# A change to a kernel

A Trainium2 kernel in raw Bass. Each change is traced through the code before it is run; then its result is given, and at the end why.

## The inputs

From the reference program:

~~~python
D_MODEL = 2048
BATCH = 1
SEQ = 256
DEPTH = 1
N_MEM = 256
BRANCH_W = 1024
N_BRANCH = 3
CHUNK = 128
SG_GROUPS = 8
SG_GROUP_W = BRANCH_W // SG_GROUPS
SSM_GROUP_W = 16
SSM_GROUPS = BRANCH_W // SSM_GROUP_W
SSM_STATE = 64
XA_HEADS = 4
XA_HEAD_DIM = BRANCH_W // XA_HEADS
N_IN = 7 * BRANCH_W + N_BRANCH * D_MODEL
EPS = 1e-6
DT_MIN = 1e-3
DT_MAX = 1e-1
EIG_CLIP = 1e-4
N_MIXERS = 2
GRID_W = 64
N_HEADS = 16
HEAD_DIM = D_MODEL // N_HEADS
WIN_H_MAX = 8
WIN_W = 16
CONV_WIDTH = 31
D_FF = 4 * D_MODEL
N_CONV_LAYERS = (DEPTH + N_MIXERS - 1) // N_MIXERS
N_NA_LAYERS = DEPTH // N_MIXERS
NORM_EPS = 1e-5
_drawn_inputs = setup_inputs
def setup_inputs(seed=0):
    out = dict(first_inputs(seed))
    for name, value in second_inputs(seed + 1).items():
        if name != "x":
            out[name + "_2"] = value
    return out
def setup_inputs(seed=0):
    import zlib
    import numpy as np
    out = dict(_drawn_inputs(seed))
    spreads = {}
    factors = {'mem_norm_g': 8.0,
     'sg_ln_g': 18.998,
     'sg_ln_b': 64.0,
     'ssm_a_re': 64.0,
     'ssm_a_im': 27.88,
     'ssm_log_dt': 28.112,
     'ssm_b_re': 38.296,
     'ssm_b_im': 38.296,
     'ssm_c_re': 37.992,
     'ssm_c_im': 38.536,
     'glu_w': 16.614,
     'glu_b': 64.0,
     'norm_mix_g_2': 6.061,
     'norm_ffn_g_2': 3.997,
     'final_norm_g_2': 7.809,
     'conv_b_pw1_2': 6.134,
     'conv_b_dw_2': 10.161,
     'conv_ln_g_2': 5.571,
     'conv_ln_b_2': 6.591,
     'conv_b_pw2_2': 4.078,
     'sg_b': 3.342}
    for name, (base, spread) in spreads.items():
        noise = np.random.default_rng([zlib.crc32(name.encode()), seed]).standard_normal(out[name].shape)
        drawn = base * np.exp(spread * noise) if base else spread * noise
        out[name] = __import__('jax').numpy.asarray(drawn.astype(out[name].dtype))
    for name, factor in factors.items():
        out[name] = (out[name] * factor).astype(out[name].dtype)
    return out
~~~

## The kernel

This version passes the check below. Parts that the changes do not touch are left out, as marked.

~~~python
import math
from contextlib import ExitStack
import numpy as np
import concourse.bass as bass
from concourse import mybir
F32 = mybir.dt.float32
F32R = mybir.dt.float32r
I32 = mybir.dt.int32
ALU = mybir.AluOpType
ACT = mybir.ActivationFunctionType
AX = mybir.AxisListType.X
T = 256
RAW, WN = 7, 4
# ... lines 14 to 17 left out
for _name, _w in (("pre", 16), ("memg", 16), ("post", 16), ("glub", 8), ("d", 8), ("mix", 16), ("ffn", 16),
                  ("fin", 16), ("bpw1", 32), ("bdw", 16), ("lng", 16), ("lnb", 16), ("bpw2", 16),
# ... lines 20 to 23 left out
class Job:
    def __init__(self, stage, t, kind, name, idx, nch):
        self.stage, self.t, self.kind, self.name, self.idx, self.nch = stage, t, kind, name, idx, nch
        self.banks, self.before, self.members = [], [], ()
        self.end = self.half = self.comb = self.evac = self.col = self.grp = 0
        self.tells = False
NEAR_S5 = ("au", "ag", "g0", "b0", "xg", "g2", "b2", "g1", "glu")
def plan():
    steps, jobs = [], []
    counts = {"half": 0, "comb": 0, "evac": 0, "grp": 0}
    held = [None] * 4
    b = 0
    def group(*members):
        nonlocal b
        for j in members:
            nb = 3 if j.stage in NEAR_S5 else 4
            for _ in range(2 if j.kind == "M" else 1):
                j.banks.append(b % nb)
                j.before.append(held[b % nb])
                held[b % nb] = j
                b = b % nb + 1
            if j.kind == "W":
                counts["comb"] += 1
                j.comb = counts["comb"]
# ... lines 48 to 54 stand in the diff
        for i in range(members[0].nch):
            for j in members:
                steps.append((j, i))
                j.end = len(steps)
    def together(stage, name, members, per, kpc):
# ... lines 60 to 63 left out
        for n, j in enumerate(members):
            if n % per == 0:
                bb = b % 4
                b = bb + 1
                j.before.append(held[bb])
            j.banks.append(bb)
            j.col = n % per * 256
            held[bb] = j
            if j.kind == "W":
                counts["comb"] += 1
                j.comb = counts["comb"]
            else:
                counts["evac"] += 1
                j.evac = counts["evac"]
# ... lines 78 to 141 left out
ON_PE = (4, 7, 10, 13, 14, 15)
ON_DVE = [t for t in range(16) if t not in ON_PE]
STEP, JOBS = plan()
NC = len(STEP)
# ... lines 146 to 149 left out
AT = {(j.stage, j.t): j for j in JOBS}
def end(stage, t):
    return AT[stage, t].end
def first(stage, t=0):
# ... lines 154 to 178 left out
    def wait_ge(self, sem, v):
        if self.seen.get(id(sem), 0) < v:
            self.e.wait_ge(sem, v)
            self.seen[id(sem)] = v
    def own(self):
        self.n += 1
        return 1
# ... lines 186 to 189 left out
def taps_plan():
# ... lines 191 to 213 left out
    for c in range(P1, end("gt", 15)):
        for j in ENDED.get(c, ()):
            if j.stage != "gt" or j.t not in ON_DVE:
                continue
            d = ON_DVE.index(j.t)
            while d >= 4 and d - 4 not in done:
                batch(("before", c))
            have = d + 1
        batch(c)
    while lanes or nxt < len(ON_DVE):
        batch("rest")
    return at
# ... lines 226 to 232 stand in the diff
HIGH_POST = range(POST + 3, POST + 11)
LN2 = P1_END
LAST_PAD = end("gt", 15)
HIGH_LN = range(LN2 + 4, LN2 + 10)
# ... lines 237 to 239 left out
def _build(nc, a, out, ctx):
    def sem(name):
        return ctx.enter_context(nc.semaphore(name))
# ... lines 243 to 247 left out
    o_raw, o_wh = 0, RAW * 4 * K1
    o_H = (RAW + WN) * 4 * K1
# ... lines 250 to 256 left out
    raw = at("raw", o_raw, RAW * CH).rearrange("p (s n) -> p s n", s=RAW)
    wl = at("wl", o_raw, RAW * CH, F32R).rearrange("p (s n) -> p s n", s=RAW)
# ... lines 259 to 266 left out
    Mf = tiles("Mf", o_M, 16)
# ... lines 268 to 304 left out
    F1 = tiles("F1", o_YB, 16)
    fold = [tiles(f"fold{i}", o_F + (8 + 4 * i) * K1, 4) for i in range(2)]
    wide = [at(f"wide{i}", o_F + i * 1152, 288) for i in range(6)]
    shifted = [at(f"shifted{i}", o_YA + i * 4 * 284 * 4, 4 * 284).rearrange("p (g x) -> p g x", g=4) for i in range(6)]
    xt = at("xt", o_M, 4096).rearrange("p (h n) -> p h n", h=2)
    finB = at("finB", o_YB, 2048)
    unseen = [at(f"unseen{h}", o_F + (20 + 2 * h) * K1, 512) for h in range(2)]
# ... lines 312 to 317 stand in the diff
    hp0 = HiLo(Yr[:, 0:32, :], 16)
    hp = HiLo(Hr, 16)
    mp = HiLo(Yr[:, 0:32, :], 16)
# ... lines 321 to 335 left out
    mA = keep[0]
    rows_sq = st[:, 18:26].rearrange("p (h g) -> p h g", h=2)
    rows_part, rows_r = st[:, 26:28], st[:, 28:30]
    def cv(name, i=0):
        off = C_OFF[name][0] + i
        return cst[:, off:off + 1]
# ... lines 342 to 351 left out
    s_raw = [sem(f"s_raw{i}") for i in range(RAW)]
# ... lines 353 to 356 left out
    s_v, s_a, s_p = sem("s_v"), sem("s_a"), sem("s_p")
    s_hi, s_low_v, s_low_g, s_mm = sem("s_hi"), sem("s_low_v"), sem("s_low_g"), sem("s_mm")
    s_half, s_comb, s_evac = sem("s_half"), sem("s_comb"), sem("s_evac")
# ... lines 360 to 380 left out
    s_psq, s_f0, s_fsq, s_xsq = sem("s_psq"), sem("s_f0"), sem("s_fsq"), sem("s_xsq")
    s_psum, s_fsum, s_xfp, s_xsum = sem("s_psum"), sem("s_fsum"), sem("s_xfp"), sem("s_xsum")
    s_mx, s_h1h, s_h1l = sem("s_mx"), sem("s_h1h"), sem("s_h1l")
# ... lines 384 to 390 stand in the diff
                                                      sem("s_cph"), sem("s_cpl"))
    s_h2h, s_h2l, s_fq, s_fqs = sem("s_h2h"), sem("s_h2l"), sem("s_fq"), sem("s_fqs")
    s_hm, s_hidh, s_hidl = sem("s_hm"), sem("s_hidh"), sem("s_hidl")
    s_first = sem("s_first")
    s_tx, s_xt, s_oq, s_fin, s_fin_a = sem("s_tx"), sem("s_xt"), sem("s_oq"), sem("s_fin"), sem("s_fin_a")
    def kept(j):
        return None if j.kind == "C" else {"au": scr[2 * j.t % 4], "ag": scr[(2 * j.t + 1) % 4], "g0": scr[j.t % 4], "xg": scr[j.t % 4],
                "g2": scr[j.t % 2], "b2": scr[2 + j.t % 2], "g1": Xf[:, j.t % 16, :], "glu": scr[j.t % 4],
                "bg": scr[j.t % 4], "b1": scr[j.t % 4], "bx": uT[:, j.t % 8, :], "q": qT[:, j.t % 8, :],
                "k": KT[:, j.t % 8, :], "b0": Mf[:, j.t % 16, :], "out": scrB[j.t % 2], "a": scrB[2 * j.t % 8],
                "gt": scrB[(2 * j.t + 1) % 8], "up": scrB[j.t % 8]}[j.stage]
    def done(w, j):
        if j.grp:
            w.wait_ge(s_grp, j.grp)
        else:
            w.wait_ge(s_mm, j.end)
    def of(j):
        return bank[j.banks[0]][:, j.col:j.col + T]
    def slot(t):
        return bank[4 + t % 2][:, 0:T]
    def conv_done(w, ts):
        w.wait_ge(s_conv, sum(t <= max(ts) for t in ON_DVE))
        for t in ON_PE:
            if t in ts:
                w.wait_ge(s_evac, AT["cv", t].evac)
    def sync(e):
        w = Waits(e)
# ... lines 418 to 430 stand in the diff
                    "(g c) x -> c g x", g=4)[:, :, r:r + 284]).then_inc(s_shift[i % 3], 16)
        e.dma_start(cst[:, 0:16], a["cst"][:, 0:16]).then_inc(s_cst0, 16)
        e.dma_start(Xf[:, 0:4, :], a["xT"][:, 0:4, :]).then_inc(s_x[0], 16)
        chunk(0)
        e.dma_start(Xf[:, 4:8, :], a["xT"][:, 4:8, :]).then_inc(s_x[1], 16)
        chunk(1)
        chunk(2)
        e.dma_start(Xf[:, 8:12, :], a["xT"][:, 8:12, :]).then_inc(s_x[2], 16)
        chunk(3)
        e.dma_start(Xf[:, 12:16, :], a["xT"][:, 12:16, :]).then_inc(s_x[3], 16)
        for c in range(4, RAW):
# ... lines 442 to 453 stand in the diff
            if j is not None and j.t in ON_PE and j.t < 14:
                shift(j.t)
            if c in (1, 3, 5, 7):
                i = c // 2
                e.dma_start(Mf[:, 4 * i:4 * i + 4, :], a["memT"][:, 4 * i:4 * i + 4, :]).then_inc(s_mem[i], 16)
# ... lines 459 to 480 left out
    def gpsimd(e):
        w = Waits(e)
        def low(c):
# ... lines 484 to 490 left out
            e.tensor_tensor(wl[:, c % RAW, :], raw[:, c % RAW, :], wh[:, c % WN, :].bitcast(F32),
                            ALU.subtract).then_inc(s_low_g, 1)
# ... lines 493 to 515 left out
        for c in range(1, NC):
# ... lines 517 to 525 left out
            if c == P1 + 10:
                w.wait_ge(s_mx, 16)
                for i in range(6):
                    e.memset(wide[i], 0.0).then_inc(s_zero, 1)
# ... lines 530 to 533 left out
    def scalar(e):
        w = Waits(e)
        def high(c):
            if c in PLAIN:
                return
            w.wait_ge(s_raw[c % RAW], 16 * (c // RAW + 1))
            if c >= WN:
                w.wait_ge(s_mm, c - WN + 1)
            e.activation(wh[:, c % WN, :], raw[:, c % RAW, :], ACT.Copy).then_inc(s_hi, 1)
# ... lines 543 to 545 left out
        def norm_across(n, dst):
            w.wait_ge(s_rb, n)
            e.activation(dst, bank[7][:, 0:T], ACT.Copy, scale=2048.0).then_inc(s_rstd, 1)
        def half(j, dst, **kw):
            w.wait_ge(s_mm, j.end)
            e.activation(dst, bank[j.banks[0]][:, T:2 * T], ACT.Copy, **kw).then_inc(s_half, 1)
        def gated(j, n, pair, **kw):
# ... lines 553 to 556 left out
            e.activation(pair.hi[:, j.t, :], s, ACT.Copy, **kw).then_inc(s_gh, 1)
        def evac(j):
# ... lines 559 to 564 left out
            elif j.stage == "av":
                w.wait_ge(s_mm, j.end)
                w.wait_ge(s_ml, 8)
                for i in range(2):
                    e.activation(vn[:, i, t * 512:t * 512 + 512], bank[j.banks[i]], ACT.Copy,
                                 accum_out=sums[:, i, t:t + 1]).then_inc(s_evac, 1)
# ... lines 571 to 573 left out
            elif j.stage == "v":
                w.wait_ge(s_mm, j.end)
                w.wait_ge(s_z, 4)
                for i in range(2):
                    e.activation(Vn[:, i, t * 512:t * 512 + 512], bank[j.banks[i]], ACT.Copy).then_inc(s_evac, 1)
# ... lines 579 to 582 left out
            elif j.stage == "ag":
# ... lines 584 to 586 left out
                w.wait_ge(s_mm, end("v", 1))
# ... lines 588 to 650 left out
            elif j.stage == "a":
                done(w, j)
                w.wait_ge(s_rstd, 4)
                if t >= 4:
                    w.wait_ge(s_pad, t - 3)
                e.activation(kept(j), of(j), ACT.Identity, bias=cv("bpw1", t)).then_inc(s_evac, 1)
            elif j.stage == "gt":
                done(w, j)
                w.wait_ge(s_hb, 1)
                if t >= 4:
                    w.wait_ge(s_pad, t - 3)
                e.activation(of(j) if t >= 14 else kept(j), of(j), ACT.Tanh, scale=0.5,
# ... lines 663 to 671 stand in the diff
                             bias=cv("bdw", t)).then_inc(s_evac, 1)
            elif j.stage == "p2":
                if t == 0:
                    e.preload_act_table(ACT.Sqrt)
                w.wait_ge(s_comb, j.comb)
                e.activation(h2.hi[:, t, :], Xf[:, t, :], ACT.Copy, scale=cv("ffn", t)).then_inc(s_h2h, 1)
# ... lines 678 to 680 left out
            elif j.stage == "up":
# ... lines 682 to 688 left out
                w.wait_ge(s_mm, FFN + 64 * q)
                e.activation(hid.hi[:, t % 16, :], kept(j), ACT.Copy).then_inc(s_hidh, 1)
            elif j.stage == "dn" and t >= 12:
                g = t - 12
                w.wait_ge(s_hidl, 64)
                for h in range(2):
                    w.wait_ge(s_evac, j.evac - 1 + h)
# ... lines 696 to 705 left out
        def softmax(c):
# ... lines 707 to 713 left out
            elif i < 10 and i % 5 == 4:
                w.wait_ge(s_tr, n + 1)
                w.wait_ge(s_mm, end("v", 1))
                e.activation(pT[:, :, s * 128:s * 128 + 128], bank[7][:, 256:512].rearrange("p (m t) -> p m t", m=2),
                             ACT.Copy).then_inc(s_pt, 1)
            elif i >= 10:
                n = 2 * h + i - 10
                w.wait_ge(s_pv, n + 1)
                e.activation(qT[:, n, :], bank[7][:, 0:T], ACT.Copy).then_inc(s_o, 1)
        def norm_v(c):
# ... lines 724 to 735 left out
            elif c in (LN_V + 4, LN_V + 5):
                i = c - LN_V - 4
                w.wait_ge(s_vrstd, 2)
                e.activation(vn[:, i, :], vn[:, i, :], ACT.Copy, scale=stat[:, 4 * i + 2:4 * i + 3]).then_inc(s_vn, 1)
        def gelu(c):
# ... lines 741 to 751 left out
            elif i == 4:
                w.wait_ge(s_gy, t + 1)
                w.wait_ge(s_mm, end("b0", 15))
                e.activation(gp.hi[:, t, :], uT[:, t, :], ACT.Copy, scale=0.5).then_inc(s_gph, 1)
        def out_first(t):
            j = AT["out", t]
# ... lines 758 to 761 left out
            e.activation(F0[:, t, :], kept(j), ACT.Copy, scale=cv("post", t)).then_inc(s_f0, 1)
# ... lines 763 to 767 left out
        def post(c):
            j = AT["out", 15]
# ... lines 770 to 773 left out
            e.activation(scrB[5], kept(j), ACT.Square, scale=cv("post", 15)).then_inc(s_fsq, 1)
            root(3, st[:, 0:2])
            e.activation(F0[:, 15, :], kept(j), ACT.Copy, scale=cv("post", 15)).then_inc(s_f0, 1)
            root(4, st[:, 4:6])
            e.preload_act_table(ACT.Tanh)
            for t in range(16):
                w.wait_ge(s_mx, t + 1)
                w.wait_ge(s_mm, c)
# ... lines 782 to 793 stand in the diff
            e.preload_act_table(ACT.Silu)
            high(LN2 + 3)
            for n, (t0, nt) in enumerate(NORMED):
# ... lines 797 to 800 left out
                for t in range(t0, t0 + nt):
                    e.activation(val[:, t - t0, :], Mf[:, t, :], ACT.Silu, scale=cv("lng", t),
                                 bias=cv("lnb", t)).then_inc(s_lsil, 1)
                w.wait_ge(s_lsil, t0 + nt)
                e.activation(cp.hi[:, t0:t0 + nt, :], val, ACT.Copy).then_inc(s_cph, 1)
                if n >= 3:
                    high(LN2 + 1 + n)
        e.preload_act_table(ACT.Sqrt)
        for i in range(4):
            for t in range(4 * i, 4 * i + 4):
                w.wait_ge(s_cst0, 16)
                w.wait_ge(s_x[i], 16)
                e.activation(hp0.hi[:, t, :], Xf[:, t, :], ACT.Copy, scale=cv("pre", t)).then_inc(s_x0h, 1)
            for c in ((0,), (1, 2), (3, 4), ())[i]:
                high(c)
        for c in range(1, NC + 1):
# ... lines 817 to 819 left out
            if c in (end("gt", 1), LAST_PAD):
# ... lines 821 to 832 left out
            if c - 1 in X_N[0:8]:
                u = 2 * X_N.index(c - 1)
                w.wait_ge(s_xn, u // 2 + 1)
                e.activation(hp.hi[:, u:u + 2, :], Xf[:, u:u + 2, :], ACT.Copy).then_inc(s_hh, 1)
            if MEM_SQ <= c < MEM_SQ + 4:
# ... lines 838 to 840 left out
                e.activation(sq0[:, 4 * i:4 * i + 4, :], Mf[:, 4 * i:4 * i + 4, :], ACT.Square).then_inc(s_xq, 1)
# ... lines 842 to 845 left out
            if MEM_N + 1 <= c < MEM_N + 9:
                u = 2 * (c - MEM_N - 1)
                w.wait_ge(s_mn, u // 2 + 1)
                w.wait_ge(s_mm, end("q", 7))
                e.activation(mp.hi[:, u:u + 2, :], Mf[:, u:u + 2, :], ACT.Copy).then_inc(s_mh, 1)
# ... lines 851 to 864 left out
            if j is not None:
                t = j.t
                w.wait_ge(s_mg, 32 + t + 1)
                w.wait_ge(s_mm, end("glu", 7))
                e.activation(mgp.hi[:, t, :], Mf[:, t, :], ACT.Copy, scale=0.5).then_inc(s_mgh, 1)
# ... lines 870 to 880 left out
                post(c)
            if c in (PIVOT + 2, NEXT + 1):
                conv_squares(0 if c == PIVOT + 2 else 1)
# ... lines 884 to 891 stand in the diff
                root(5, keep[1])
            if FFN + 6 < c <= FFN + 22 and (c - FFN) % 2 == 1:
                n = (c - FFN - 7) // 2
                w.wait_ge(s_tx, n + 1)
                e.activation(xt[:, n % 2, n // 2 * 512:n // 2 * 512 + 512], bank[4 + n % 3], ACT.Copy).then_inc(s_xt, 1)
        w.wait_ge(s_fin_a, 2)
        e.dma_start(out[:, 1, 0:1024], xt[:, 1, 0:1024]).then_inc(s_out, 16)
    def vector(e):
        w = Waits(e)
        def low(c):
# ... lines 902 to 904 left out
            e.tensor_tensor(wl[:, c % RAW, :], raw[:, c % RAW, :], wh[:, c % WN, :].bitcast(F32),
                            ALU.subtract).then_inc(s_low_v, 1)
# ... lines 907 to 930 left out
        def scaled(i, buf, gname, r, s_scaled, s_high, pair, s_low):
# ... lines 932 to 935 left out
            if i >= 2:
                u = 2 * i - 4
                w.wait_ge(s_high, i - 1)
                e.tensor_tensor(pair.lo[:, u:u + 2, :], buf[:, u:u + 2, :], pair.hi[:, u:u + 2, :].bitcast(F32),
                                ALU.subtract).then_inc(s_low, 1)
        def add_half(j, dst):
            w.wait_ge(s_half, j.half)
            e.tensor_tensor(dst, dst, bank[j.banks[0]][:, 0:T], ALU.add).then_inc(s_comb, 1)
# ... lines 944 to 947 left out
        def gated(j, n, other, pair, scale=None):
# ... lines 949 to 953 left out
            if scale is None:
                e.tensor_tensor(pair.lo[:, j.t, :], s, pair.hi[:, j.t, :].bitcast(F32), ALU.subtract).then_inc(s_gl, 1)
            else:
                e.scalar_tensor_tensor(pair.lo[:, j.t, :], s, scale, pair.hi[:, j.t, :].bitcast(F32), ALU.mult,
                                       ALU.subtract).then_inc(s_gl, 1)
        def evac(j):
# ... lines 960 to 988 left out
            elif j.stage in ("b2", "b1"):
# ... lines 990 to 997 left out
                e.tensor_tensor(Mf[:, t, :], Mf[:, t, :], kept(j), ALU.add).then_inc(s_mg, 1)
# ... lines 999 to 1003 left out
            elif j.stage == "glu":
                add_half(j, kept(j))
                w.wait_ge(s_comb, j.comb)
                e.tensor_scalar(kept(j), kept(j), cv("glub", t), 0.5, ALU.add, ALU.mult).then_inc(s_glb, 1)
# ... lines 1008 to 1016 left out
            elif j.stage == "gt":
                if t == 0:
                    e.tensor_scalar(hb, cvs("bpw1")[:, 16:32], 0.5, None, ALU.mult).then_inc(s_hb, 1)
                taps(("before", j.end))
                if t < 15:
                    w.wait_ge(s_evac, j.evac)
                if t in ON_PE:
                    w.wait_ge(s_zero, ON_PE.index(t) + 1)
                    pad = wide[ON_PE.index(t)]
                else:
                    d = ON_DVE.index(t)
# ... lines 1028 to 1032 left out
                if t == 15:
                    taps("rest")
                    centre(2)
                    centre(3)
                    w.wait_ge(s_ctr, 3)
                    w.wait_ge(s_fold, 1)
                    e.tensor_tensor(fold[0], fold[0], Mf[:, 8:12, :], ALU.add).then_inc(s_fold, 1)
# ... lines 1040 to 1046 stand in the diff
                    e.tensor_tensor(fold[1], fold[1], F1[:, 8:12, :], ALU.add).then_inc(s_fold, 1)
                    w.wait_ge(s_fold, 7)
                    w.wait_ge(s_lsq, 4)
                    fold_to_one(1, F1, 7)
                    low(j.end + 3)
            elif j.stage == "p2":
                done(w, j)
                e.scalar_tensor_tensor(Xf[:, t, :], bk[:, 0:T], cv("bpw2", t), Xf[:, t, :], ALU.add,
# ... lines 1055 to 1059 left out
                e.scalar_tensor_tensor(h2.lo[:, t, :], Xf[:, t, :], cv("ffn", t), h2.hi[:, t, :].bitcast(F32), ALU.mult,
                                       ALU.subtract).then_inc(s_h2l, 1)
                w.wait_ge(s_fq, t + 1)
                if t == 0:
                    e.tensor_scalar(keep[0], scrB[0], 1.0, None, ALU.mult).then_inc(s_fqs, 1)
                else:
                    w.wait_ge(s_fqs, t)
                    e.tensor_tensor(keep[0], keep[0], scrB[t % 8], ALU.add).then_inc(s_fqs, 1)
            elif j.stage == "up":
# ... lines 1069 to 1072 left out
                e.tensor_tensor(s, s, keep[1], ALU.mult).then_inc(s_v, w.own())
# ... lines 1074 to 1077 left out
                e.tensor_tensor(hid.lo[:, t % 16, :], s, hid.hi[:, t % 16, :].bitcast(F32),
                                ALU.subtract).then_inc(s_hidl, 1)
            elif j.stage == "dn":
# ... lines 1081 to 1085 left out
                w.wait_ge(s_mm, j.end)
                w.wait_ge(s_xt, 8)
                for h in range(2):
                    x = xt[:, h, g * 512:g * 512 + 512]
                    e.tensor_tensor(x, x, bank[j.banks[h]], ALU.add).then_inc(s_evac, 1)
# ... lines 1091 to 1100 left out
        def last_half(j, h):
            if h == 0:
                w.wait_ge(s_first, 1)
            else:
                w.wait_ge(s_mm, j.end)
            x, row_r = xt[:, h, 1536:2048], rows_r[:, h:h + 1]
            e.tensor_tensor(x, x, bank[j.banks[h]], ALU.add).then_inc(s_evac, 1)
# ... lines 1108 to 1133 left out
        def vexp(dst, x, t1, t2):
# ... lines 1135 to 1150 left out
            for i, c in enumerate((1 / 720, 1 / 120, 1 / 24, 1 / 6, 0.5, 1.0)):
                w.wait_ge(s_v, w.n)
                e.scalar_tensor_tensor(dst, dst, c, x, ALU.add, ALU.mult).then_inc(s_v, w.own())
                if i == 0:
                    e.tensor_tensor(t1, t1, t2, ALU.subtract).then_inc(s_v, w.own())
# ... lines 1156 to 1197 left out
        def s5_scales():
# ... lines 1199 to 1216 left out
            e.tensor_tensor(V(15), V(15), V(0), ALU.subtract).then_inc(s_v, w.own())
# ... lines 1218 to 1234 left out
            e.tensor_tensor(Cs[:, 0, :, :], Cs[:, 0, :, :], ct[:, 1, :, :], ALU.subtract).then_inc(s_v, w.own())
# ... lines 1236 to 1238 left out
            e.scalar_tensor_tensor(Cs[:, 1, :, :], Cs[:, 1, :, :], -1.0, ct[:, 0, :, :], ALU.mult,
                                   ALU.subtract).then_inc(s_s5, 1)
        def s5_main(c):
# ... lines 1242 to 1254 left out
            elif i == 2:
                w.wait_ge(s_m, n + 1)
                e.tensor_tensor(wm1[:, 0, :], wm1[:, 0, :], wm2[:, 1, :], ALU.add).then_inc(s_v, w.own())
                e.tensor_tensor(wm1[:, 1, :], wm1[:, 1, :], wm2[:, 0, :], ALU.subtract).then_inc(s_v, w.own())
# ... lines 1259 to 1264 left out
            elif i == 4:
# ... lines 1266 to 1270 left out
                else:
                    w.wait_ge(s_mm, end("v", 1))
# ... lines 1273 to 1275 left out
        def s5_out(t):
# ... lines 1277 to 1280 left out
            e.tensor_tensor(uT[:, t, :], uT[:, t, :], bank[6][:, T:2 * T], ALU.subtract).then_inc(s_s5y, 1)
        def gelu(c):
# ... lines 1283 to 1293 left out
            elif i == 4:
                w.wait_ge(s_gph, t + 1)
                w.wait_ge(s_gy, t + 1)
                e.scalar_tensor_tensor(gp.lo[:, t, :], y, 0.5, gp.hi[:, t, :].bitcast(F32), ALU.mult,
                                       ALU.subtract).then_inc(s_gpl, 1)
        def norm_v(c):
            if c == LN_V:
                w.wait_ge(s_evac, AT["av", 1].evac)
# ... lines 1302 to 1355 left out
        def out_first(t):
            w.wait_ge(s_psq, t + 1)
            if t == 0:
                e.tensor_scalar(keep[0], scrB[2], 1.0, None, ALU.mult).then_inc(s_psum, 1)
            else:
                w.wait_ge(s_psum, t)
                e.tensor_tensor(keep[0], keep[0], scrB[2 + t % 2], ALU.add).then_inc(s_psum, 1)
        def out_second(t):
# ... lines 1364 to 1369 left out
            if t == 0:
                e.tensor_scalar(keep[2], scrB[6], 1.0, None, ALU.mult).then_inc(s_xfp, 1)
            else:
                e.tensor_tensor(keep[2], keep[2], scrB[6], ALU.add).then_inc(s_xfp, 1)
# ... lines 1374 to 1382 left out
        def post(c):
# ... lines 1384 to 1422 left out
            for t in range(16):
                w.wait_ge(s_wide, 2)
                if t >= 2:
                    w.wait_ge(s_h1l, t - 1)
                w.wait_ge(s_v, w.n)
                e.scalar_tensor_tensor(slot(t), Xf[:, t, :], cv("mix", t), bank[7][:, T:2 * T], ALU.mult,
                                       ALU.mult).then_inc(s_mx, 1)
# ... lines 1430 to 1432 left out
                w.wait_ge(s_mx, t + 1)
                w.wait_ge(s_h1h, t + 1)
                e.tensor_tensor(h1.lo[:, t, :], slot(t), h1.hi[:, t, :].bitcast(F32),
                                ALU.subtract).then_inc(s_h1l, 1)
# ... lines 1437 to 1439 left out
        def taps(c):
            for lane, d, j in TAPS.get(c, ()):
# ... lines 1442 to 1444 left out
                if j == 0:
                    w.wait_ge(s_wdw, 1)
                    w.wait_ge(s_pad, t + 1)
                    if d >= 2:
                        w.wait_ge(s_conv, d - 1)
                    e.tensor_scalar(ac, pad[:, 0:T], wj, cv("bdw", t), ALU.mult, ALU.add).then_inc(s_v, w.own())
                    lane_at[lane] = w.n
                else:
                    w.wait_ge(s_v, lane_at[lane])
                    if j < 30:
                        e.scalar_tensor_tensor(ac, pad[:, j:j + T], wj, ac, ALU.mult, ALU.add).then_inc(s_v, w.own())
                        lane_at[lane] = w.n
                    else:
# ... lines 1458 to 1463 stand in the diff
            w.wait_ge(s_fold, n + 1)
            e.tensor_tensor(f[:, 0, :], f[:, 0, :], f[:, 1, :], ALU.add).then_inc(s_fold, 1)
            w.wait_ge(s_fold, n + 2)
            w.wait_ge(s_ctr, 4)
            e.tensor_tensor(f[:, 0, :], f[:, 0, :], src[:, 12, :], ALU.add).then_inc(s_fold, 1)
        def centre(n):
# ... lines 1470 to 1483 stand in the diff
            e.tensor_tensor(mm, m, m, ALU.mult).then_inc(s_v, w.own())
            w.wait_ge(s_v, w.n)
            e.scalar_tensor_tensor(rs, sq, 1e-5, mm, ALU.add, ALU.subtract).then_inc(s_lneps, 1)
# ... lines 1487 to 1492 left out
            across(mr, 2, s_dg)
            low(LN2 + 2)
            def times(n):
# ... lines 1496 to 1503 stand in the diff
                t0, nt = NORMED[n]
                w.wait_ge(s_cph, n + 1)
                e.tensor_tensor(cp.lo[:, t0:t0 + nt, :],
                                bank[4 + n % 2][:, 0:nt * T].rearrange("p (n t) -> p n t", n=nt),
                                cp.hi[:, t0:t0 + nt, :].bitcast(F32), ALU.subtract).then_inc(s_cpl, 1)
            times(0)
            for n, (t0, nt) in enumerate(NORMED):
                f = Mf[:, t0:t0 + nt, :]
                w.wait_ge(s_v, w.n)
                w.wait_ge(s_wide, 4)
                e.tensor_tensor(f, f, row(bank[7][:, T:2 * T]).broadcast_to((128, nt, T)),
                                ALU.subtract).then_inc(s_lns, 1)
# ... lines 1516 to 1521 left out
        for i in range(4):
            for t in range(4 * i, 4 * i + 4):
                w.wait_ge(s_x0h, t + 1)
                e.scalar_tensor_tensor(hp0.lo[:, t, :], Xf[:, t, :], cv("pre", t), hp0.hi[:, t, :].bitcast(F32),
                                       ALU.mult, ALU.subtract).then_inc(s_x0l, 1)
# ... lines 1527 to 1530 left out
        for c in range(1, NC + 1):
# ... lines 1532 to 1577 left out
            if j is not None:
# ... lines 1579 to 1581 left out
                e.scalar_tensor_tensor(mgp.lo[:, t, :], Mf[:, t, :], 0.5, mgp.hi[:, t, :].bitcast(F32), ALU.mult,
                                       ALU.subtract).then_inc(s_mgl, 1)
# ... lines 1584 to 1595 left out
            if c == POST:
                post(c)
                e.tensor_scalar(cvs("wdw"), cvs("wdw"), 0.5, None, ALU.mult).then_inc(s_wdw, 1)
            if P1 <= c <= P1_END:
# ... lines 1600 to 1617 stand in the diff
                rstd(5, keep[1], 1e-5)
    def tensor(e):
        w = Waits(e)
        ACTS = {"bx": (hp0, s_x0l, 1, 0), "q": (hp0, s_x0l, 1, 0), "av": (hp, s_hl, 2, 0), "k": (mp, s_ml, 2, 0),
# ... lines 1622 to 1624 left out
                "out": (mgp, s_mgl, 1, 0), "p1g": (h1, s_h1l, 1, 0), "a": (h1, s_h1l, 1, 0), "gt": (h1, s_h1l, 1, 0), "p2g": (cp, s_cpl, 0, 0),
# ... lines 1626 to 1634 left out
        def chunk(c):
            j, i = STEP[c]
            pair, s_act, per, n0 = ACTS.get(j.stage, (None,) * 4)
            n0 = j.t // 4 * 16 if j.stage == "dn" else n0
            if i == 0:
# ... lines 1640 to 1647 stand in the diff
            s, r = c % WN, c % RAW
            first_part, last_part = i == 0, i == j.nch - 1
            if j.kind != "W":
                low_there(c)
            if j.kind == "G":
                ins = chunk_for_all(j, i, s, r, pair, s_act, per)
            elif j.kind == "M":
                for kk in range(2):
# ... lines 1656 to 1659 left out
                    for h in range(2):
                        xh = pair.hi[:, k, h * 128:h * 128 + 128]
                        xl = pair.lo[:, k, h * 128:h * 128 + 128]
                        dst = bank[j.banks[h]]
# ... lines 1664 to 1666 left out
            elif j.kind == "W":
                dst = bank[j.banks[0]]
# ... lines 1669 to 1689 left out
            ins.then_inc(s_mm, 1)
        def last_chunks():
            j, (pair, s_act, per, n0) = STEP[NC - 1][0], ACTS["dn"]
            for h in range(2):
                for c in range(NC - 4, NC):
                    s, r, i = c % WN, c % RAW, STEP[c][1]
                    low_there(c)
                    for kk in range(2):
# ... lines 1698 to 1703 left out
                        dst = bank[j.banks[h]]
                        e.matmul(dst, xh, rh, start=False, stop=False)
                        e.matmul(dst, xh, rl, start=False, stop=False)
                        ins = e.matmul(dst, xl, rh, start=False, stop=c == NC - 1 and kk == 1)
                    if h == 1:
                        ins.then_inc(s_mm, 1)
                if h == 0:
                    ins.then_inc(s_first, 1)
        def chunk_for_all(lead, i, s, r, pair, s_act, per):
            n = len(lead.members)
            for kk in range(lead.kpc):
                k = lead.kpc * i + kk
                w.wait_ge(s_act, ready(per, k))
                for m, j in enumerate(lead.members):
                    if k == 0:
# ... lines 1719 to 1726 stand in the diff
                    if j.kind == "W":
                        both = bank[j.banks[0]]
                        e.matmul(both.rearrange("p (h t) -> p h t", h=2), lh, pair.both[:, :, k, :], start=a, stop=z,
                                 skip_group_check=True)
# ... lines 1731 to 1758 left out
        def bu(tt):
            w.wait_ge(s_u, tt + 1)
            w.wait_ge(s_bc, 64)
            w.wait_ge(s_evac, AT["v", 1].evac)
# ... lines 1763 to 1781 left out
        def softmax(c):
            h, i = divmod(c - ATT, 12)
            n, s = 2 * h + i // 5, i // 5
            if i < 10 and i % 5 == 0:
                w.wait_ge(s_comb, AT["k", 7].comb)
# ... lines 1787 to 1801 left out
            elif i >= 10:
                n = 2 * h + i - 10
                w.wait_ge(s_evac, AT["v", 1].evac)
# ... lines 1805 to 1810 left out
        def taps(c, j):
            w.wait_ge(s_raw[c % RAW], 16 * (c // RAW + 1))
            w.wait_ge(s_shift[j.idx % 3], 64 * (j.idx // 3 + 1))
            for m in range(8):
                for g in range(4):
                    n = 32 * (8 * g + m)
                    ins = e.matmul(bank[j.banks[0]][32 * g:32 * g + 32, 0:T], raw[:, c % RAW, n:n + 32],
                                   shifted[j.idx][:, g, 4 * m:4 * m + T], start=m == 0, stop=m == 7)
            ins.then_inc(s_mm, 1)
# ... lines 1820 to 1824 left out
        def sums_conv():
            w.wait_ge(s_mA, 1)
            w.wait_ge(s_fold, 6)
            stats(fold[0][:, 0, :], 0, first_part=True)
            w.wait_ge(s_fold, 10)
            stats(fold[1][:, 0, :], 2)
        def norm_conv():
            w.wait_ge(s_fold, 11)
# ... lines 1833 to 1841 stand in the diff
            w.wait_ge(s_dg, 4)
            e.matmul(bank[7][:, T:2 * T], unit, dg[:, 2:4, :], start=True, stop=True).then_inc(s_wide, 1)
        for c in range(NC):
# ... lines 1845 to 1899 left out
            if c == PIVOT:
                conv_done(w, range(4))
                w.wait_ge(s_eps, 4)
                sum_of(7, Mf, range(4), first_part=True, last_part=True).then_inc(s_piv, 1)
# ... lines 1904 to 1910 left out
            if FFN + 6 <= c < FFN + 22 and (c - FFN) % 2 == 0:
                n = (c - FFN - 6) // 2
                w.wait_ge(s_comb, AT["p2", 15].comb)
# ... lines 1914 to 1940 left out
def kernel(**x):
# ... lines 1942 to 2005 left out
    aps = {k: nc.dram_tensor(f"in_{k}", v.shape, mybir.dt.from_np(v.dtype), kind="ExternalInput").ap()
           for k, v in arrays.items()}
    aps["padded"] = nc.dram_tensor("padded", (6, 128, 288), F32).ap()
# ... lines 2009 to 2013 left out
~~~

## The check

Each version is built for the chip and then run in the instruction-level simulator with its race detector on. The run must end, and the outputs must be finite and agree with the reference within bounds. A version can fail by a data race, a semaphore race, a deadlock, NaN or inf, wrong values, a read of memory that it has not written, or a refusal by the build. The simulator fills memory that was never written with NaN and refuses most reads of bytes that still belong to an earlier tile.

## Change 1, to the kernel above

~~~diff
--- before.py
+++ after.py
@@ -48,7 +48,7 @@
                 if j.stage not in ("p2", "dn"):
                     counts["half"] += 1
                     j.half = counts["half"]
-            else:
+            elif j.kind != "C" or j.t < 13:
                 counts["evac"] += len(j.banks)
                 j.evac = counts["evac"]
             jobs.append(j)
@@ -226,7 +226,7 @@
 TAPS = taps_plan()
 PIVOT, NEXT = end("gt", 8) + 2, end("gt", 12) + 2
 OUT, FFN = first("out"), first("up")
-CENTRED = ((0, 4), (4, 4), (8, 4), (12, 1), (13, 2), (15, 1))
+CENTRED = ((0, 4), (4, 4), (8, 4), (12, 1), (13, 1), (14, 1), (15, 1))
 NORMED = ((0, 1), (1, 1)) + tuple((t, 2) for t in range(2, 16, 2))
 NORMED_FOR = [next(n + 1 for n, (t, nt) in enumerate(NORMED) if t <= k < t + nt) for k in range(16)]
 POST = end("out", 15)
@@ -312,6 +312,7 @@
     extra = [at(f"extra{i}", o_F + (33 + i) * K1, T) for i in range(2)]
     keep = [at(f"keep{i}", o_F + 16 * K1 + i * K1, T) for i in range(4)]
     scrB = [at(f"scrB{i}", o_F + 20 * K1 + i * K1, T) for i in range(8)]
+    pivot = keep[1:4]
     dg = at("dg", o_F + 35 * K1, 512).rearrange("p (n t) -> p n t", n=4)
     unit = at("unit", o_F + 37 * K1, 128)
     bank = [ctx.enter_context(nc.psum_tensor(f"bank{i}", [128, 512], F32))[:, :] for i in range(8)]
@@ -384,7 +385,7 @@
     s_grp, s_unit, s_dg, s_wide, s_xf15 = sem("s_grp"), sem("s_unit"), sem("s_dg"), sem("s_wide"), sem("s_xf15")
     s_wdw, s_hb, s_pad, s_conv = sem("s_wdw"), sem("s_hb"), sem("s_pad"), sem("s_conv")
     s_zero, s_fold = sem("s_zero"), sem("s_fold")
-    s_away = sem("s_away")
+    s_away, s_away14 = sem("s_away"), sem("s_away14")
     s_shift = [sem(f"s_shift{i}") for i in range(3)]
     s_piv, s_mA, s_ctr, s_lsq, s_lnm = sem("s_piv"), sem("s_mA"), sem("s_ctr"), sem("s_lsq"), sem("s_lnm")
     s_lneps, s_lnroot, s_lns, s_lsil, s_cph, s_cpl = (sem("s_lneps"), sem("s_lnroot"), sem("s_lns"), sem("s_lsil"),
@@ -418,13 +419,10 @@
         def chunk(c):
             j, i = STEP[c]
             e.dma_start(raw[:, c % RAW, :], a[j.name][j.idx, i, :, :]).then_inc(s_raw[c % RAW], 16)
-        def shift(t, between=()):
+        def shift(t):
             i = ON_PE.index(t)
             w.wait_ge(s_pad, t + 1)
             e.dma_start(a["padded"][i, :, :], wide[i]).then_inc(s_away, 16)
-            for c in between:
-                w.wait_ge(s_mm, c - RAW + 1)
-                chunk(c)
             w.wait_ge(s_away, 16 * (i + 1))
             for r in range(4):
                 e.dma_start(shifted[i][32 * r:32 * r + 32, :, :], a["padded"][i, :, :].rearrange(
@@ -442,12 +440,7 @@
             chunk(c)
         e.dma_start(cst[:, 16:NCONST], a["cst"][:, 16:NCONST]).then_inc(s_cst, 16)
         for c in range(1, NC + 1):
-            if c == LAST_PAD - 2:
-                shift(14)
-            if c == LAST_PAD:
-                shift(15, between=(LN2 + 1,))
-                chunk(LN2 + 2)
-            if c + RAW - 1 < NC and c not in (LAST_PAD - 2, LAST_PAD - 1):
+            if c + RAW - 1 < NC:
                 w.wait_ge(s_mm, c)
                 chunk(c + RAW - 1)
             j = ended(c - 2, "gt")
@@ -663,9 +656,14 @@
                              bias=hb[:, t:t + 1]).then_inc(s_evac, 1)
                 if t == 15:
                     e.preload_act_table(ACT.Sqrt)
+                    w.wait_ge(s_pad, 16)
+                    for g in range(4):
+                        o = 32 * g
+                        e.activation(shifted[5][o:o + 32, g, :], wide[5][o:o + 32, g:g + 284],
+                                     ACT.Copy).then_inc(s_shift[2], 4)
                     conv_squares(2)
                     conv_squares(3)
-            elif j.stage == "cv":
+            elif j.stage == "cv" and t < 13:
                 w.wait_ge(s_mm, j.end)
                 w.wait_ge(s_h1l, 16)
                 e.activation(Mf[:, t, :], bank[j.banks[0]][:, 0:T], ACT.Identity, scale=0.5,
@@ -782,12 +780,21 @@
                 e.activation(h1.hi[:, t, :], slot(t), ACT.Copy).then_inc(s_h1h, 1)
                 if t % 2 == 1:
                     high(c + 3 + t // 2)
+        def shift_away(t):
+            w.wait_ge(s_pad, t + 1)
+            e.dma_start(a["padded"][ON_PE.index(t), :, :], wide[ON_PE.index(t)]).then_inc(s_away14, 16)
+        def shift_back(t):
+            i = ON_PE.index(t)
+            w.wait_ge(s_away14, 16)
+            for r in range(4):
+                e.dma_start(shifted[i][32 * r:32 * r + 32, :, :], a["padded"][i, :, :].rearrange(
+                    "(g c) x -> c g x", g=4)[:, :, r:r + 284]).then_inc(s_shift[i % 3], 16)
         def conv_squares(n):
             t0, nt = CENTRED[n]
             w.wait_ge(s_ctr, n + 1)
             e.activation(F1[:, t0:t0 + nt, :], Mf[:, t0:t0 + nt, :], ACT.Square).then_inc(s_lsq, 1)
         def norm_conv():
-            conv_squares(5)
+            conv_squares(6)
             high(LN2 + 2)
             w.wait_ge(s_lneps, 1)
             e.activation(st[:, 10:12], st[:, 10:12], ACT.Sqrt).then_inc(s_lnroot, 1)
@@ -884,8 +891,12 @@
             if c == PIVOT:
                 w.wait_ge(s_piv, 1)
                 e.activation(mA, bank[7][:, 0:T], ACT.Copy, scale=4.0).then_inc(s_mA, 1)
-            if c == LN2 - 1:
-                conv_squares(4)
+            if c == end("gt", 14) + 1:
+                shift_away(14)
+            if c == end("gt", 14) + 2:
+                shift_back(14)
+            if c in (LN2 - 2, LN2 - 1):
+                conv_squares(4 if c == LN2 - 2 else 5)
             if c == LN2:
                 norm_conv()
             if c == FFN + 3:
@@ -1040,7 +1051,16 @@
                     w.wait_ge(s_evac, j.evac)
                 e.scalar_tensor_tensor(pad[:, 15:271], of(j) if t >= 14 else kept(j), 1.0, kept(AT["a", t]), ALU.add,
                                        ALU.mult).then_inc(s_pad, 1)
+                if t == 14:
+                    fold_early()
                 if t == 15:
+                    w.wait_ge(s_pad, 16)
+                    for r in range(4):
+                        for g in range(4):
+                            if g != r:
+                                e.tensor_scalar(shifted[5][32 * r:32 * r + 32, g, :],
+                                                wide[5][32 * g:32 * g + 32, r:r + 284], 1.0, None,
+                                                ALU.mult).then_inc(s_shift[2], 4)
                     w.wait_ge(s_fold, 3)
                     fold_to_one(0, Mf, 3)
                     w.wait_ge(s_lsq, 3)
@@ -1458,6 +1478,12 @@
                         w.wait_ge(s_h1l, t + 1)
                         e.scalar_tensor_tensor(Mf[:, t, :], pad[:, j:j + T], wj, ac, ALU.mult,
                                                ALU.add).then_inc(s_conv, 1)
+        def fold_early():
+            w.wait_ge(s_ctr, 2)
+            w.wait_ge(s_mx, 16)
+            e.tensor_tensor(fold[0], Mf[:, 0:4, :], Mf[:, 4:8, :], ALU.add).then_inc(s_fold, 1)
+            w.wait_ge(s_lsq, 2)
+            e.tensor_tensor(fold[1], F1[:, 0:4, :], F1[:, 4:8, :], ALU.add).then_inc(s_fold, 1)
         def fold_to_one(i, src, n):
             f = fold[i]
             e.tensor_tensor(f[:, 0:2, :], f[:, 0:2, :], f[:, 2:4, :], ALU.add).then_inc(s_fold, 1)
@@ -1470,14 +1496,22 @@
             t0, nt = CENTRED[n]
             m = Mf[:, t0:t0 + nt, :]
             w.wait_ge(s_mA, 1)
+            if t0 >= 13:
+                j = AT["cv", t0]
+                w.wait_ge(s_mm, j.end)
+                w.wait_ge(s_h1l, 16)
+                w.wait_ge(s_v, w.n)
+                e.scalar_tensor_tensor(Mf[:, t0, :], bank[j.banks[0]][:, 0:T], 0.5, pivot[t0 - 13], ALU.mult,
+                                       ALU.subtract).then_inc(s_ctr, 1)
+                return
             conv_done(w, range(t0, t0 + nt))
             e.tensor_tensor(m, m, row(mA).broadcast_to((128, nt, T)), ALU.subtract).then_inc(s_ctr, 1)
         def norm_conv():
             m, sq = st[:, 14:16], st[:, 16:18]
             mm, rs, mr = st[:, 8:10], st[:, 10:12], st[:, 12:14]
-            w.wait_ge(s_lsq, 5)
+            w.wait_ge(s_lsq, 6)
             e.tensor_tensor(fold[1][:, 1, :], F1[:, 13, :], F1[:, 14, :], ALU.add).then_inc(s_fold, 1)
-            centre(5)
+            centre(6)
             w.wait_ge(s_lnm, 1)
             e.tensor_scalar(st[:, 14:18], bank[7][:, 0:4], 1.0, None, ALU.mult).then_inc(s_v, w.own())
             w.wait_ge(s_v, w.n)
@@ -1496,8 +1530,8 @@
                 t0, nt = NORMED[n]
                 f = Mf[:, t0:t0 + nt, :]
                 w.wait_ge(s_wide, 3)
-                w.wait_ge(s_ctr, 6)
-                w.wait_ge(s_lsq, 6)
+                w.wait_ge(s_ctr, 7)
+                w.wait_ge(s_lsq, 7)
                 e.tensor_tensor(f, f, row(bank[6][:, 0:T]).broadcast_to((128, nt, T)),
                                 ALU.mult).then_inc(s_v, w.own())
             def low_part(n):
@@ -1600,18 +1634,16 @@
                 taps(c)
             if c in (PIVOT + 1, NEXT):
                 centre(0 if c == PIVOT + 1 else 1)
+            if c == NEXT:
+                for t in (13, 14, 15):
+                    e.tensor_scalar(pivot[t - 13], mA, cv("bdw", t), None, ALU.subtract).then_inc(s_v, w.own())
+            if c == LN2 - 2:
+                centre(4)
             if c == LN2 - 1:
-                centre(4)
-                w.wait_ge(s_ctr, 5)
+                centre(5)
+                w.wait_ge(s_ctr, 6)
                 w.wait_ge(s_fold, 6)
                 e.tensor_tensor(fold[0][:, 1, :], Mf[:, 13, :], Mf[:, 14, :], ALU.add).then_inc(s_fold, 1)
-            if c == NEXT + 2:
-                w.wait_ge(s_ctr, 2)
-                w.wait_ge(s_mx, 16)
-                e.tensor_tensor(fold[0], Mf[:, 0:4, :], Mf[:, 4:8, :], ALU.add).then_inc(s_fold, 1)
-            if c == NEXT + 3:
-                w.wait_ge(s_lsq, 2)
-                e.tensor_tensor(fold[1], F1[:, 0:4, :], F1[:, 4:8, :], ALU.add).then_inc(s_fold, 1)
             if c == LN2:
                 norm_conv()
             if c == FFN + 3:
@@ -1640,8 +1672,10 @@
                 for before in j.before:
                     if before is not None and before.kind == "W":
                         w.wait_ge(s_comb, before.comb)
+                    elif before is not None and before.evac:
+                        w.wait_ge(s_evac, before.evac)
                     elif before is not None:
-                        w.wait_ge(s_evac, before.evac)
+                        w.wait_ge(s_ctr, before.t - 8)
             if j.kind == "C":
                 taps(c, j)
                 return
@@ -1719,8 +1753,10 @@
                         for before in j.before:
                             if before is not None and before.kind == "W":
                                 w.wait_ge(s_comb, before.comb)
+                            elif before is not None and before.evac:
+                                w.wait_ge(s_evac, before.evac)
                             elif before is not None:
-                                w.wait_ge(s_evac, before.evac)
+                                w.wait_ge(s_ctr, before.t - 8)
                     o = (kk * n + m) * 128
                     lh, ll = wh[:, s, o:o + 128], wl[:, r, o:o + 128]
                     a, z = k == 0 and j.col == 0, k == 15
@@ -1833,9 +1869,9 @@
             stats(fold[0][:, 1, :], 0)
             w.wait_ge(s_fold, 12)
             stats(fold[1][:, 1, :], 2)
-            w.wait_ge(s_ctr, 6)
+            w.wait_ge(s_ctr, 7)
             stats(Mf[:, 15, :], 0)
-            w.wait_ge(s_lsq, 6)
+            w.wait_ge(s_lsq, 7)
             stats(F1[:, 15, :], 2).then_inc(s_lnm, 1)
             w.wait_ge(s_dg, 3)
             e.matmul(bank[6][:, 0:T], unit, dg[:, 0:2, :], start=True, stop=True).then_inc(s_wide, 1)
~~~

### Trace

1. The hunks, in order.
- `plan()`: kind "C" jobs with t >= 13 get no `evac` number.
- `CENTRED` has seven entries; tiles 13 and 14 are separate.
- `pivot = keep[1:4]` is an alias. `s_away14` is new.
- sync: `shift(14)`, `shift(15)` and the chunk skips are gone.
- scalar: copies into `shifted[5]`; cv evacuation only for t < 13; `shift_away`/`shift_back` for 14; squares renumbered to 4, 5 and 6.
- vector: twelve copies into `shifted[5]`, `fold_early`, and `centre` from PSUM for t0 >= 13; pivots are written at `NEXT`.
- tensor: a bank released by cv 13 to 15 waits on `s_ctr`; the `norm_conv` thresholds become 7.

2. Does numbering by `evac` stay consistent? ACT skips exactly the three increments that the plan no longer counts (`t < 13` on both sides). Later jobs take their numbers from the same counter. `conv_done` reads `AT["cv", t].evac` only for t in the range given; `centre` returns before it for t0 = 13, 14 and 15, and the other printed call uses `range(4)`. No printed wait uses a cv number of 0.

3. Is each bank release right? `before.t - 8` gives 5, 6 and 7 for cv 13, 14 and 15. The DVE increments are centre(0..3) = 1..4, centre(4) = 5 (tile 13), centre(5) = 6 (tile 14) and centre(6) = 7 (tile 15). Each increment sits on the instruction that reads the bank, so the next matmul into it follows completion. cv 15's release comes at the start of DVE `norm_conv`, after a wait on `s_lsq` 6.

4. Is the arithmetic preserved? Old: Mf = 0.5*bank + bdw, then minus mA. New: pivot = mA - bdw, and 0.5*bank - pivot gives the same. The operands are one PSUM input and one SBUF input with an fp32 output, which VectorE may take. `w.wait_ge(s_v, w.n)` covers the pivot write. mA is ready because centre(1), just before on DVE, has waited on `s_mA`.

5. Are `keep[1:4]` free from `NEXT` to cv 15? `keep[2]` was the `s_xfp` sum of the out phase, and `keep[1]` is next written by rstd(5) at FFN + 3. The byte ranges are o_F + 16..20 K1; folds take 8..16, scrB 20..28, and wide ends at 6912 bytes. The tap accumulator's `ac` is named in omitted lines, so a clash there cannot be checked.

6. Does `shifted[5]` receive the right bytes? The DMA form gives shifted[32r+c, g, x] = padded[32g+c, r+x]. ACT writes g = r: rows 32g, source column g. DVE writes the twelve g != r blocks: destination rows 32r, source rows 32g, columns r to r+284. The maximum is 3 + 284 = 287 of 288. All 16 blocks are covered. Starts are 0, 32, 64 and 96 with 32 rows each; the DVE copies have one tensor input, so the two-quadrant hazard does not arise. Both engines wait on `s_pad` 16, and DVE had waited `s_zero` 6 before writing the pad, so the zero margins are ordered too.

7. Does the count agree? idx 5 uses `s_shift[2]`, with threshold 64*(5//3+1) = 128. Tile 10 (idx 2) gave 64 by DMA; ACT gives 4*4 = 16 and DVE 12*4 = 48, total 128. Can new increments meet tile 10's wait for 64? Before writing pad 15, DVE runs centre(2), which waits for cv 10's evacuation, and PE passed its wait of 64 before that. ACT waits on `s_pad` 16 and follows. At 128 every increment is needed, so no other mixture meets it. The overview of the Trainium skill gives 1 as the compute increment and 16 for DMA; here compute adds 4 on a semaphore DMAs also use. The printed code shows no builder check against it, so this remains a risk rather than a finding.

8. Tile 14: idx 4 uses `s_shift[1]`, threshold 128, with 64 from tile 7 and 64 from the ACT queue. pad 15 is written after centre(1), which waited on cv 7's evacuation, so the wait for 64 has already passed. The read of `padded[4]` follows `s_away14` 16. The DMA page of the Trainium skill requires the completion wait between dependent DMAs, and it is present. Tiles below 14 stay on sync with `s_away` 16..64.

9. Can the new ACT wait on `s_pad` 16 deadlock? DVE for tile 15 runs taps("rest"), centre(2), centre(3), waits `s_ctr` 3 and `s_fold` 1, adds into fold[0], waits for ACT's tanh, then writes the pad. None needs `s_lsq` 3 or 4; those waits come after the pad and the copies. ACT issued the tanh before its wait. conv_squares(2) and (3) then follow, and DVE proceeds.

10. `fold_early` runs at end("gt",14), waiting `s_ctr` 2 and `s_lsq` 2. centre(1) and conv_squares(1) sit at end("gt",12)+2 and +3. Is gt 14 later? A pair a/gt holds 32 weight blocks of 128 columns and a chunk holds 8, which suggests 4 chunks per tile. The old LAST_PAD - 2 for shift(14) matches end("gt",14)+2. So gt 14 ends at least 8 chunks after gt 12. Fold counts: 1 and 2 early, 3 for tiles 8..11, 4..6, 7, 8..10, then 11 and 12. All thresholds match.

11. Does sync refill safely? chunk(c+6) reuses the slot of chunk c-1 after `s_mm` c. The old detours moved LAST_PAD+4 and +5 as LN2+1 and LN2+2, so LN2 = LAST_PAD+3; cv 13, 14 and 15 thus plausibly end at LN2-2, LN2-1 and LN2. The loop now loads every chunk once, in order.

12. Squares: ACT writes F1[13], F1[14] and F1[15] after `s_ctr` 5, 6 and 7, giving `s_lsq` 5, 6 and 7. DVE adds F1 13 + 14 after 6. PE and `times` wait for 7. The in-place scaling of Mf therefore follows the last square. Overwriting the conv buffers later follows `s_lnm`, which PE issues after cv 15.

13. Forecast: no fault appears on the printed lines. The riskiest new access is PE's read of `shifted[5]`, filled by two engines; `w.wait_ge(s_shift[j.idx % 3], 64 * (j.idx // 3 + 1))` at 128 closes it. Residual risks are the increment of 4 and the hidden use of `keep`. A pass is expected.

Verdict before the run: it passes the check (chance of passing: 75 in 100).

### Result

The version passed the check. It also gave the right result on a Trainium2 chip.

## Why change 1 passed

A near version failed with a semaphore race:

~~~text
SemaphoreRace: Activation (I-4107) increments semaphore 222:s_away from 64 to 80 and is not ordered after SP (I-979)'s wait for it >= 64, which can be met by SP (I-977) (incremented it to 64) and also by this update: on hardware the wait may pass after either.
~~~

From that version to this one:

~~~diff
--- before.py
+++ after.py
@@ -386,5 +386,5 @@
     s_wdw, s_hb, s_pad, s_conv = sem("s_wdw"), sem("s_hb"), sem("s_pad"), sem("s_conv")
     s_zero, s_fold = sem("s_zero"), sem("s_fold")
-    s_away = sem("s_away")
+    s_away, s_away14 = sem("s_away"), sem("s_away14")
     s_shift = [sem(f"s_shift{i}") for i in range(3)]
     s_piv, s_mA, s_ctr, s_lsq, s_lnm = sem("s_piv"), sem("s_mA"), sem("s_ctr"), sem("s_lsq"), sem("s_lnm")
@@ -783,8 +783,8 @@
         def shift_away(t):
             w.wait_ge(s_pad, t + 1)
-            e.dma_start(a["padded"][ON_PE.index(t), :, :], wide[ON_PE.index(t)]).then_inc(s_away, 16)
+            e.dma_start(a["padded"][ON_PE.index(t), :, :], wide[ON_PE.index(t)]).then_inc(s_away14, 16)
         def shift_back(t):
             i = ON_PE.index(t)
-            w.wait_ge(s_away, 16 * (i + 1))
+            w.wait_ge(s_away14, 16)
             for r in range(4):
                 e.dma_start(shifted[i][32 * r:32 * r + 32, :, :], a["padded"][i, :, :].rearrange(
~~~

The easiest place to break is the move of tile 14's round trip through `padded` to the ACT queue while SP still does the others. SP handles tiles 4, 7, 10 and 13 and waits for `s_away` at 16, 32, 48 and 64. ACT's `shift_away(14)` waits only for `s_pad` 15, and no printed line puts its store after SP's wait for 64. The near version let that store increment `s_away`. The message says this: Activation (I-4107) raises it from 64 to 80, unordered with SP (I-979)'s wait, which SP (I-977) should meet.

The passing line is `.then_inc(s_away14, 16)`, with its own `w.wait_ge(s_away14, 16)`. One DMA increments that semaphore, and only SP's stores increment `s_away`, so each wait has one meaning. The rule is in the message, and the DMA page of the Trainium skill gives the reason. A DMA's 16 comes as separate increments, so two DMAs in flight on one semaphore can meet a wait before the earlier data has landed. On a chip, the near version could likely read `padded[3]` back too early (not run).

`s_shift[1]` is still shared by tile 7 on SP and tile 14 on ACT. There `centre(1)` has waited for tile 7's evacuation before DVE writes pad 14, so PE's wait for 64 is already past.

The trace in hindsight. The forecast was right. Step 8 decided it, but thinly: it checked that `s_away14` 16 precedes the read-back and that SP keeps `s_away` 16..64, without asking what a shared counter would do. Step 13 named `shifted[5]` as the riskiest access instead.

Step 8 argues from pad 15, though ACT's tile 14 work is gated by `s_pad` 15, which is pad 14; `centre(1)` precedes that too.

The pass settles step 7's doubt: increments of 4 are accepted, with 16 + 48 + 64 = 128, although the overview page gives 1 for compute. It also settles step 5's doubt about `keep` for this run. Steps 5, 10 and 11 rested partly on left-out lines; step 10's four chunks per tile and step 11's end positions were inferred.

To carry over. When one of several DMAs sharing a semaphore moves to another issuing engine, check that, for every earlier wait on it, the wait or the increments that it counts are ordered before the moved DMA's increment, or that the moved DMA has its own semaphore.
